# A change to a kernel

A Trainium2 kernel in Tile for eight cores. Each change is traced through the code before it is run; then its result is given, and at the end why.

## The inputs

From the reference program:

~~~python
D_MODEL = 1024
BATCH = 1
SEQ = 512
DEPTH = 1
MEM_LEN = 256
CHUNK = 128
A_GROUPS = 8
A_WIDTH = D_MODEL
A_GROUP_DIM = A_WIDTH // A_GROUPS
SB_HEADS = 8
SB_HEAD_DIM = D_MODEL // SB_HEADS
SB_WIDTH = SB_HEADS * SB_HEAD_DIM
Q_BLOCK = 128
MEM_HEADS = 4
MEM_HEAD_DIM = 128
MEM_WIDTH = MEM_HEADS * MEM_HEAD_DIM
N_EXPERTS = 64
TOP_K = 8
N_GROUPS = 8
TOPK_GROUPS = 4
EXPERT_HIDDEN = 256
SHARED_HIDDEN = 256
ROUTED_SCALE = 2.5
MOE_BLOCK = 256
LN_EPS = 1e-5
ALPHA = (2 * DEPTH) ** 0.25
BETA = (8 * DEPTH) ** -0.25
IN_WIDTH = 2 * A_WIDTH + 3 * SB_WIDTH + 2 * D_MODEL
kernel_name = "hybrid_gmlp_stickbreak_mem_moe_deepnorm"
~~~

The reference program's inputs, by name, type and shape, before any split over the cores:

~~~text
x: bfloat16 [1, 512, 1024]
mem: bfloat16 [1, 256, 1024]
ln_in_g: bfloat16 [1024]
ln_in_b: bfloat16 [1024]
w_in: bfloat16 [1, 1024, 7168]
b_in: bfloat16 [1, 7168]
ln_v_g: bfloat16 [1, 1024]
ln_v_b: bfloat16 [1, 1024]
w_spatial: bfloat16 [1, 8, 128, 128]
b_spatial: bfloat16 [1, 8, 128]
w_out: bfloat16 [1, 1024, 1024]
ln1_g: bfloat16 [1, 1024]
ln1_b: bfloat16 [1, 1024]
w_mem_q: bfloat16 [1, 1024, 512]
w_mem_kv: bfloat16 [1, 1024, 1024]
w_mem_o: bfloat16 [1, 512, 1024]
ln2_g: bfloat16 [1, 1024]
ln2_b: bfloat16 [1, 1024]
w_router: bfloat16 [1, 1024, 64]
router_bias: bfloat16 [1, 64]
w_exp_gate: bfloat16 [1, 64, 1024, 256]
w_exp_up: bfloat16 [1, 64, 1024, 256]
w_exp_down: bfloat16 [1, 64, 256, 1024]
w_sh_gate: bfloat16 [1, 1024, 256]
w_sh_up: bfloat16 [1, 1024, 256]
w_sh_down: bfloat16 [1, 256, 1024]
ln3_g: bfloat16 [1, 1024]
ln3_b: bfloat16 [1, 1024]
~~~

## The kernel

This version passes the check below.

~~~python
import contextlib
import concourse.bass as bass
from concourse import mybir
from concourse import masks
F32 = mybir.dt.float32
BF = mybir.dt.bfloat16
U32 = mybir.dt.uint32
I32 = mybir.dt.int32
AF = mybir.ActivationFunctionType
ALU = mybir.AluOpType
AX = mybir.AxisListType.X
CH = ("core_a", "core_b", "hbm")
GR = [list(range(8))]
ALPHA = 2.0 ** 0.25
EPS = 1e-5
BIG = 60000.0
INFLIGHT = 1280 * 1024
NW = 23
LNEXP = "natural_log_exp_and_others"
EXPTANH = "exp_and_others"
def input_shard_spec():
    return {
        "w_spatial": (None, CH, None, None),
        "b_spatial": (None, CH, None),
        "ln_v_g": (None, CH),
        "ln_v_b": (None, CH),
        "w_mem_kv": (None, None, CH),
        "w_exp_gate": (None, CH, None, None),
        "w_exp_up": (None, CH, None, None),
        "w_exp_down": (None, CH, None, None),
    }
def kernel(tc, ins, outs):
    nc = tc.nc
    with contextlib.ExitStack() as st:
        aps = {k: v[tuple(slice(None) for _ in v.shape)] for k, v in ins.items()}
        st.enter_context(tc.manual_schedule())
        _body(tc, nc, aps, outs[0], st)
def _body(tc, nc, ins, out, st):
    V, S, G, T = nc.vector, nc.scalar, nc.gpsimd, nc.tensor
    const = st.enter_context(tc.sbuf_pool(name="const", bufs=1))
    wts = st.enter_context(tc.sbuf_pool(name="wts", bufs=1))
    sb = st.enter_context(tc.sbuf_pool(name="sb", bufs=1))
    dram = st.enter_context(tc.tile_pool(name="dram", bufs=1, space=bass.MemoryType.DRAM))
    ps = st.enter_context(tc.psum_pool(name="ps", bufs=8))
    w4 = st.enter_context(tc.sbuf_pool(name="w4", bufs=NW))
    def psf(n=512):
        return ps.tile([128, n], F32, tag="ps", name="psf")
    def psb(n=1024):
        return ps.tile([128, n], BF, tag="ps", name="psb")
    def warm(n):
        p = psf()
        for _ in range(n):
            T.matmul(out=p[:].rearrange("p (a b) -> p a b", a=4), lhsT=ones[:], rhs=ones[:].unsqueeze(1).to_broadcast([128, 4, 128]), start=True, stop=True)
    def wtile(shape):
        return w4.tile(shape, BF, tag="w4", name="w4")
    X2d = dram.tile([640, 1024], BF, name="X2d")
    ACC = [dram.tile([640, 1024], BF, name="ACC%d" % i) for i in range(2)]
    allo = dram.tile([512, 1024], BF, name="allo")
    x = ins["x"][0]
    x_sb = sb.tile([128, 4, 1024], BF, tag="s8a", name="x_sb")
    for tt in range(4):
        nc.sync.dma_start(out=x_sb[:, tt, :], in_=x[tt * 128:(tt + 1) * 128, :])
    S.preload_act_table_set(LNEXP)
    ones = const.tile([128, 128], BF, name="ones")
    V.memset(ones[:], 1.0)
    neg1 = const.tile([128, 128], BF, name="neg1")
    V.memset(neg1[:], -1.0)
    ident = const.tile([128, 128], BF, name="ident")
    masks.make_identity(nc, ident[:])
    rows = const.tile([16, 128], BF, name="rows")
    for i, nm in enumerate(["ln_in_g", "ln_in_b"]):
        nc.gpsimd.dma_start(out=rows[8 * i:8 * i + 8, :], in_=ins[nm].rearrange("(k p) -> k p", p=128))
    rowsb = const.tile([8, 128], BF, name="rowsb")
    negL = const.tile([128, 128], BF, name="negL")
    G.affine_select(out=negL[:], in_=neg1[:], pattern=[[-1, 128]], compare_op=ALU.is_ge, fill=0.0, base=0, channel_multiplier=1)
    ust = const.tile([128, 128], BF, name="ust")
    G.affine_select(out=ust[:], in_=ones[:], pattern=[[1, 128]], compare_op=ALU.is_gt, fill=0.0, base=0, channel_multiplier=-1)
    ioti = const.tile([128, 128], I32, name="ioti")
    G.iota(ioti[:], pattern=[[1, 128]], base=0, channel_multiplier=0)
    pI = const.tile([128, 2], I32, name="pI")
    G.iota(pI[:, 0:1], pattern=[[0, 1]], base=0, channel_multiplier=1)
    halfr = const.tile([1, 128], BF, name="halfr")
    V.memset(halfr[:], 0.5)
    eps = const.tile([128, 1], F32, name="eps")
    V.memset(eps[:], EPS)
    pid = nc.partition_id()
    b_in7 = ins["b_in"][0].rearrange("(s n) -> s n", s=7)
    nc.gpsimd.dma_start(out=rowsb[0:7, :], in_=b_in7[:, bass.ds(pid * 128, 128)])
    nc.gpsimd.dma_start(out=rowsb[7:8, :], in_=ins["ln_v_g"])
    brow = const.tile([1, 2, 128], BF, name="brow")
    nc.gpsimd.dma_start(out=brow[:], in_=b_in7[1:5:3, bass.ds(pid * 128, 128)].unsqueeze(0))
    bsr = const.tile([1, 128], BF, name="bsr")
    nc.gpsimd.dma_start(out=bsr[:], in_=ins["b_spatial"][0])
    chain = []
    def big(out, in_):
        d = nc.sync.dma_start(out=out, in_=in_)
        size = 2
        for n in out.shape:
            size *= n
        total = size
        for prev, psize in reversed(chain):
            total += psize
            if total > INFLIGHT:
                tc.add_manual_dep(d.ins, prev.ins.name, mybir.DependencyInfo(mybir.DependencyClass.Sync, mybir.DependencyReason.DATA), reason="load order")
                break
        chain.append((d, size))
    xo = sb.tile([128, 512], BF, name="xo")
    memm = sb.tile([128, 4096], BF, tag="s8e", name="memm")
    mem_sb = memm[:, 0:2048].rearrange("p (m d) -> p m d", m=2)
    w_in = ins["w_in"][0]
    SEC = (1, 0, 3, 2, 4, 5, 6)
    win = [wtile([128, 8, 2, 128]) for _ in range(4)]
    def wsec(s, k):
        i = SEC.index(s)
        return win[i // 2][:, k, i % 2, :]
    big(out=mem_sb, in_=ins["mem"][0].rearrange("(m p) d -> p m d", p=128))
    for i, s_ in enumerate(SEC):
        nc.sync.dma_start(out=win[i // 2][:, :, i % 2, :], in_=w_in[:, bass.ds(pid * 128 + s_ * 1024, 128)].rearrange("(k p) n -> p k n", p=128))
    wsp = sb.tile([128, 128], BF, name="wsp")
    for h in range(2):
        nc.sync.dma_start(out=xo[h * 64:(h + 1) * 64, :], in_=x[bass.ds(pid * 64, 64), h * 512:(h + 1) * 512])
    nc.sync.dma_start(out=wsp[:], in_=ins["w_spatial"][0, 0])
    lvb = const.tile([128, 128], BF, name="lvb")
    nc.sync.dma_start(out=lvb[:], in_=ins["ln_v_b"][0].partition_broadcast(128))
    pairm = const.tile([128, 128], F32, name="pairm")
    for h in range(2):
        G.tensor_add(out=pairm[:, h * 64:(h + 1) * 64], in0=ident[:, 0:64], in1=ident[:, 64:128])
    G.tensor_scalar_mul(out=pairm[:], in0=pairm[:], scalar1=0.5)
    BCN = ["ln_in_g", "ln_in_b", "ln1_g", "ln1_b", "ln2_g", "ln2_b", "ln3_g", "ln3_b"]
    rows8 = const.tile([16, 512], BF, name="rows8")
    for v, nm in enumerate(BCN):
        src = ins[nm] if nm.startswith("ln_in") else ins[nm][0]
        nc.gpsimd.dma_start(out=rows8[2 * v:2 * v + 2, :], in_=src.rearrange("(h d) -> h d", h=2))
    pick8 = const.tile([16, 8, 2, 64], BF, name="pick8")
    G.memset(pick8[:], 1.0)
    G.affine_select(out=pick8[:], in_=pick8[:], pattern=[[-2, 8], [-1, 2], [0, 64]], compare_op=ALU.is_equal, fill=0.0, base=0, channel_multiplier=1)
    bc = {}
    def make_bc(nm, eng):
        v = BCN.index(nm)
        p = psf()
        T.matmul(out=p[:], lhsT=pick8[:, v, :, :].rearrange("r h t -> r (h t)"), rhs=rows8[:], start=True, stop=True)
        bc[nm] = const.tile([128, 512], BF, name="bc_" + nm)
        if eng is S:
            S.activation(out=bc[nm][:], in_=p[:], func=AF.Copy)
        else:
            V.tensor_copy(out=bc[nm][:], in_=p[:])
    wkv = wts.tile([128, 8, 128], BF, name="wkv")
    big(out=wkv[:], in_=ins["w_mem_kv"][0].rearrange("(k p) n -> p k n", p=128))
    wout, wmq, wmo = [], [], []
    for q in range(4):
        wout.append(wtile([128, 2, 1024]))
        big(out=wout[q][:], in_=ins["w_out"][0, q * 256:(q + 1) * 256, :].rearrange("(k p) n -> p k n", p=128))
    for q in range(2):
        wmq.append(wtile([128, 4, 512]))
        big(out=wmq[q][:], in_=ins["w_mem_q"][0, q * 512:(q + 1) * 512, :].rearrange("(k p) n -> p k n", p=128))
    for q in range(2):
        wmo.append(wtile([128, 2, 1024]))
        big(out=wmo[q][:], in_=ins["w_mem_o"][0, q * 256:(q + 1) * 256, :].rearrange("(k p) n -> p k n", p=128))
    wr = wts.tile([128, 8, 64], BF, name="wr")
    big(out=wr[:], in_=ins["w_router"][0].rearrange("(k p) n -> p k n", p=128))
    rbias = const.tile([64, 64], BF, name="rbias")
    big(out=rbias[:], in_=ins["router_bias"][0].partition_broadcast(64))
    zt = sb.tile([128, 1024], BF, tag="zt", name="zt")
    G.memset(zt[:], 0.0)
    big(out=X2d[512:640, :], in_=zt[:])
    wsg, wsu, wsd = wtile([128, 8, 256]), wtile([128, 8, 256]), wtile([128, 2, 1024])
    big(out=wsg[:], in_=ins["w_sh_gate"][0].rearrange("(k p) n -> p k n", p=128))
    big(out=wsu[:], in_=ins["w_sh_up"][0].rearrange("(k p) n -> p k n", p=128))
    big(out=wsd[:], in_=ins["w_sh_down"][0].rearrange("(k p) n -> p k n", p=128))
    def load_expert(e):
        g, u, d = wtile([128, 8, 256]), wtile([128, 8, 256]), wtile([128, 2, 1024])
        big(out=g[:], in_=ins["w_exp_gate"][0, e].rearrange("(k p) n -> p k n", p=128))
        big(out=u[:], in_=ins["w_exp_up"][0, e].rearrange("(k p) n -> p k n", p=128))
        big(out=d[:], in_=ins["w_exp_down"][0, e].rearrange("(k p) n -> p k n", p=128))
        return g, u, d
    def load_dyn(r):
        g, u, d = wtile([128, 8, 256]), wtile([128, 8, 256]), wtile([128, 2, 1024])
        big(out=g[:], in_=ins["w_exp_gate"][0][bass.ds(r, 1)].rearrange("o (k p) n -> p (o k) n", p=128))
        big(out=u[:], in_=ins["w_exp_up"][0][bass.ds(r, 1)].rearrange("o (k p) n -> p (o k) n", p=128))
        big(out=d[:], in_=ins["w_exp_down"][0][bass.ds(r, 1)].rearrange("o (k p) n -> p (o k) n", p=128))
        return g, u, d
    wexp = [load_expert(e) for e in range(3)]
    for i in range(10):
        big(out=ACC[i % 2][i // 2 * 128:(i // 2 + 1) * 128, :], in_=zt[:])
    wexp += [load_expert(e) for e in range(3, 8)]
    def rsqrt(rs, var):
        S.activation(out=rs, in_=var, func=AF.Ln, bias=eps[:rs.shape[0]])
        S.activation(out=rs, in_=rs, func=AF.Exp, scale=-0.5)
    xn = sb.tile([128, 4, 1024], BF, tag="s8b", name="xn")
    scr = sb.tile([128, 1024], BF, tag="f2a", name="scr")
    vac = sb.tile([128, 4, 4], F32, name="vac")
    def dve_stats(tt):
        stt = sb.tile([128, 2, 6], F32, tag="bnst", name="bnst", bufs=2)
        for h in range(2):
            V.bn_stats(out=stt[:, h, :], in_=x_sb[:, tt, h * 512:(h + 1) * 512])
        V.bn_aggr(out=vac[:, tt, 0:2], in_=stt[:])
    def norm(tt):
        V.tensor_scalar(out=xn[:, tt, :], in0=x_sb[:, tt, :], scalar1=vac[:, tt, 0:1], scalar2=vac[:, tt, 2:3], op0=ALU.subtract, op1=ALU.mult)
    pxt = [psb() for _ in range(4)]
    memT = memm[:, 2048:4096].rearrange("p (k m) -> p k m", k=8)
    mem_p = [psb() for _ in range(2)]
    def mem_t(k4):
        pt = mem_p[k4]
        for k in range(4):
            for m in range(2):
                T.transpose(out=pt[:, (k * 2 + m) * 128:(k * 2 + m + 1) * 128],
                            in_=mem_sb[:, m, (k4 * 4 + k) * 128:(k4 * 4 + k + 1) * 128], identity=ident[:])
    def mem_e(k4):
        pt = mem_p[k4]
        S.activation(out=memT[:, k4 * 4:k4 * 4 + 4, :].rearrange("p k m -> p (k m)"), in_=pt[:], func=AF.Copy)
    HPOS = {0: 0, 1: 1, 2: 2, 3: 3}
    xT = sb.tile([128, 8, 512], BF, tag="s8c", name="xT")
    def xev(hv):
        for k in (0, 4, 1, 5, 2, 6, 3, 7):
            src = pxt[hv * 2 + k // 4][:, (k % 4) * 256:(k % 4 + 1) * 256]
            dst = xT[:, k, hv * 256:(hv + 1) * 256]
            if k >= 4:
                S.activation(out=dst, in_=src, func=AF.Identity, bias=vec[:, 8 + k:9 + k], scale=vec[:, k:k + 1])
            else:
                V.tensor_scalar(out=dst, in0=src, scalar1=vec[:, k:k + 1], scalar2=vec[:, 8 + k:9 + k], op0=ALU.mult, op1=ALU.add)
    def xpt(tt):
        for k in range(8):
            c = (k % 4) * 256 + HPOS[tt] % 2 * 128
            T.transpose(out=pxt[HPOS[tt] // 2 * 2 + k // 4][:, c:c + 128], in_=xn[:, tt, k * 128:(k + 1) * 128], identity=ident[:])
    warm(12)
    vec = const.tile([128, 32], F32, name="vec")
    S.activation(out=scr[:], in_=x_sb[:, 1, :], func=AF.Copy, scale=1.0 / 1024, accum_out=vac[:, 1, 0:1])
    dve_stats(0)
    rsqrt(vac[:, 0, 2:3], vac[:, 0, 1:2])
    dve_stats(2)
    V.tensor_scalar_mul(out=vac[:, 1, 3:4], in0=vac[:, 1, 0:1], scalar1=-1.0 / 32)
    S.activation(out=scr[:], in_=x_sb[:, 1, :], func=AF.Square, scale=1.0 / 32, bias=vac[:, 1, 3:4], accum_out=vac[:, 1, 1:2])
    norm(0)
    rsqrt(vac[:, 1, 2:3], vac[:, 1, 1:2])
    rsqrt(vac[:, 2, 2:3], vac[:, 2, 1:2])
    xpt(0)
    dve_stats(3)
    rsqrt(vac[:, 3, 2:3], vac[:, 3, 1:2])
    pt = psb()
    T.transpose(out=pt[:, 0:16], in_=rows[:], identity=ident[0:16, 0:16])
    warm(2)
    mem_t(0)
    mem_t(1)
    norm(1)
    V.tensor_copy(out=vec[:, 0:16], in_=pt[:, 0:16])
    norm(2)
    norm(3)
    xpt(1)
    xpt(2)
    warm(2)
    xpt(3)
    xev(0)
    xev(1)
    warm(4)
    KORD = (0, 1, 2, 3, 4, 5, 6, 7)
    vb = sb.tile([128, 4, 128], BF, name="vb")
    va = sb.tile([128, 4, 128], F32, name="va")
    vst = sb.tile([128, 8], F32, name="vst")
    for tt in range(4):
        pv = psf()
        T.matmul(out=pv[:, 0:128], lhsT=ones[0:1, :], rhs=brow[:, 0, :], start=True, stop=False)
        for i, k in enumerate(KORD):
            T.matmul(out=pv[:, 0:128], lhsT=xT[:, k, tt * 128:(tt + 1) * 128], rhs=wsec(1, k), start=False, stop=(i == 7))
        S.activation(out=va[:, tt, :], in_=pv[:, 0:128], func=AF.Gelu)
        if 0 < tt < 3:
            mem_e(tt - 1)
        stt = sb.tile([128, 6], F32, tag="vst6", name="vst6", bufs=2)
        V.bn_stats(out=stt[:], in_=va[:, tt, :])
        V.bn_aggr(out=vst[:, 2 * tt:2 * tt + 2], in_=stt[:])
        V.scalar_tensor_tensor(out=vst[:, 2 * tt + 1:2 * tt + 2], in0=vst[:, 2 * tt:2 * tt + 1], scalar=vst[:, 2 * tt:2 * tt + 1],
                               in1=vst[:, 2 * tt + 1:2 * tt + 2], op0=ALU.mult, op1=ALU.add)
        if tt == 0:
            pt = psb()
            T.transpose(out=pt[:, 0:8], in_=rowsb[:], identity=ident[0:8, 0:8])
            V.tensor_copy(out=vec[:, 16:24], in_=pt[:, 0:8])
            hb = const.tile([128, 2], F32, name="hb")
            V.tensor_scalar_mul(out=hb[:], in0=vec[:, 21:23], scalar1=0.5)
    vsta = sb.tile([128, 8, 8], F32, name="vsta")
    kva = sb.tile([128, 8, 256], BF, tag="s8a", name="kva")
    mT = sb.tile([128, 8, 64], BF, name="mT")
    gl = sb.tile([128, 4, 8], F32, name="gl")
    xst = contextlib.ExitStack()
    cc = xst.enter_context(tc.collective(replica_groups=GR, shared_outs=[vsta[:], kva[:], mT[:], X2d[0:512, :], gl[:]], sems=5))
    r_v, r_kv, r_m, r_x, r_g = cc.sems
    cc.remote_dma_broadcast_einops(vsta[:], vst[:], remote_sem=r_v, repeat="R p f -> S p R f")
    cc.wait_inc(r_v, 16, acquire=[vsta[:]])
    def proj(s):
        p = psf()
        for i, k in enumerate(KORD):
            T.matmul(out=p[:], lhsT=wsec(s, k), rhs=xT[:, k, :], start=(i == 0), stop=(i == 7))
        return p
    iotf = const.tile([128, 128], BF, name="iotf")
    G.tensor_copy(out=iotf[:], in_=ioti[:])
    V.tensor_single_scalar(out=pI[:, 1:2], in_=pI[:, 0:1], scalar=15, op=ALU.bitwise_and)
    pF = const.tile([128, 2], F32, name="pF")
    G.tensor_copy(out=pF[:], in_=pI[:])
    phi = const.tile([128, 1], F32, name="phi")
    G.tensor_sub(out=phi[:], in0=pF[:, 0:1], in1=pF[:, 1:2])
    G.tensor_scalar_mul(out=phi[:], in0=phi[:], scalar1=4.0)
    dump = const.tile([128, 1], F32, name="dump")
    G.tensor_scalar_add(out=dump[:], in0=pF[:, 0:1], scalar1=512.0)
    ndump = const.tile([128, 1], F32, name="ndump")
    G.tensor_scalar_mul(out=ndump[:], in0=dump[:], scalar1=-1.0)
    tok2 = const.tile([128, 4, 2], F32, name="tok2")
    for a in range(4):
        G.tensor_copy(out=tok2[:, a, 0:1], in_=phi[:])
        G.tensor_scalar_add(out=tok2[:, a, 1:2], in0=pF[:, 1:2], scalar1=16.0 * a)
    r5 = sb.tile([128, 4, 8, 5], BF, name="r5")
    G.tensor_copy(out=r5[:, :, :, 0:2], in_=tok2[:].unsqueeze(2).to_broadcast([128, 4, 8, 2]))
    G.memset(r5[:, :, :, 4], 1.0)
    r5e = sb.tile([128, 2, 4, 5], BF, name="r5e")
    G.tensor_copy(out=r5e[:, :, :, 0:2], in_=tok2[:].unsqueeze(1).to_broadcast([128, 2, 4, 2]))
    G.memset(r5e[:, :, :, 4], 1.0)
    sl = sb.tile([128, 40], BF, name="sl")
    G.memset(sl[:, 32:40], 0.0)
    def own_stats(src):
        bs = sb.tile([128, 6], F32, tag="obs", name="obs", bufs=2)
        V.bn_stats(out=bs[:], in_=src)
        mv = sb.tile([128, 2], F32, tag="omv", name="omv", bufs=3)
        V.bn_aggr(out=mv[:], in_=bs[:])
        return mv
    def ln_own(src, big_op=None, mv=None):
        mv = mv or own_stats(src)
        pc = psf()
        T.matmul(out=pc[:, 0:2], lhsT=pairm[:], rhs=mv[:], start=True, stop=True)
        ms = sb.tile([128, 4], F32, tag="oms", name="oms", bufs=4)
        V.tensor_copy(out=ms[:, 0:2], in_=pc[:, 0:2])
        V.tensor_sub(out=ms[:, 2:3], in0=mv[:, 0:1], in1=pc[:, 0:1])
        if big_op is not None:
            big_op(ms[:, 0:1])
        V.scalar_tensor_tensor(out=ms[:, 1:2], in0=ms[:, 2:3], scalar=ms[:, 2:3], in1=ms[:, 1:2], op0=ALU.mult, op1=ALU.add)
        rsqrt(ms[:, 3:4], ms[:, 1:2])
        return ms[:, 0:1], ms[:, 3:4]
    pu = proj(0)
    gu = sb.tile([128, 512], F32, tag="f2a", name="gu")
    S.activation(out=gu[:], in_=pu[:], func=AF.Gelu, bias=vec[:, 16:17])
    S.preload_act_table_set(LNEXP)
    mvo = own_stats(xo[:])
    kT = sb.tile([128, 512], BF, name="kT")
    qT = sb.tile([128, 512], BF, name="qT")
    p = proj(3)
    V.tensor_scalar_add(out=kT[:], in0=p[:], scalar1=vec[:, 19:20])
    trin = const.tile([128, 128], BF, name="trin")
    V.tensor_scalar(out=trin[:], in0=ust[:], scalar1=1e30, scalar2=-1e30, op0=ALU.mult, op1=ALU.add)
    til = const.tile([128, 128], BF, name="til")
    V.tensor_scalar_mul(out=til[:], in0=negL[:], scalar1=-0.5)
    wsm = sb.tile([128, 128], BF, name="wsm")
    V.tensor_mul(out=wsm[:], in0=wsp[:], in1=til[:])
    p = proj(2)
    V.tensor_scalar(out=qT[:], in0=p[:], scalar1=vec[:, 18:19], scalar2=128.0 ** -0.5, op0=ALU.add, op1=ALU.mult)
    pt = psb()
    T.transpose(out=pt[:, 0:128], in_=wsm[:], identity=ident[:])
    wsT = sb.tile([128, 128], BF, name="wsT")
    V.tensor_copy(out=wsT[:], in_=pt[:, 0:128])
    NKB = [512 - 128 * kb for kb in range(4)]
    zs, exs, sps, ats = [], [], [], []
    spat = sb.tile([128, 8, 512], BF, tag="s8d", name="spat")
    for kb in range(4):
        n = NKB[kb]
        z = psf()
        T.matmul(out=z[:, 0:n], lhsT=kT[:, kb * 128:(kb + 1) * 128], rhs=qT[:, kb * 128:512], start=True, stop=True)
        zs.append(z)
    pvb = psf()
    for tt in range(4):
        c = slice(tt * 128, (tt + 1) * 128)
        T.matmul(out=pvb[:, c], lhsT=ones[0:1, :], rhs=brow[:, 1, :], start=True, stop=False)
        for i, k in enumerate(KORD):
            T.matmul(out=pvb[:, c], lhsT=xT[:, k, c], rhs=wsec(4, k), start=False, stop=(i == 7))
    pB = psf()
    T.matmul(out=pB[:, 0:128], lhsT=lvb[:], rhs=wsT[:], start=True, stop=False)
    T.matmul(out=pB[:, 0:128], lhsT=halfr[:], rhs=bsr[:], start=False, stop=True)
    B2 = sb.tile([128, 128], F32, name="B2")
    pga = proj(5)
    for kb in range(4):
        n = NKB[kb]
        ex = sb.tile([128, n], F32, tag="ex%d" % kb, name="ex")
        V.tensor_scalar_min(out=ex[:], in0=zs[kb][:, 0:n], scalar1=30.0)
        exs.append(ex)
    pgb = proj(6)
    vsum = sb.tile([128, 8], F32, name="vsum")
    V.tensor_reduce(out=vsum[:], in_=vsta[:].rearrange("p r c -> p c r"), axis=AX, op=ALU.add)
    vm = sb.tile([128, 4, 2], F32, name="vm")
    V.tensor_scalar_mul(out=vm[:].rearrange("p a b -> p (a b)"), in0=vsum[:], scalar1=0.125)
    vv = sb.tile([128, 4], F32, name="vv")
    V.tensor_mul(out=vv[:], in0=vm[:, :, 0], in1=vm[:, :, 0])
    V.tensor_sub(out=vv[:], in0=vm[:, :, 1], in1=vv[:])
    V.tensor_scalar_max(out=vv[:], in0=vv[:], scalar1=0.0)
    vr = sb.tile([128, 4], F32, name="vr")
    for kb in range(4):
        m = NKB[kb]
        S.activation(out=exs[kb][:], in_=exs[kb][:], func=AF.Exp)
        S.activation(out=exs[kb][:], in_=exs[kb][:], func=AF.Ln, bias=1.0)
        sp = spat[:, kb, :]
        V.tensor_tensor(out=sp[:, 0:m], in0=exs[kb][:], in1=zs[kb][:, 0:m], op=ALU.max)
        V.tensor_mul(out=sp[:, 0:128], in0=sp[:, 0:128], in1=ust[:])
        sps.append(sp)
        if kb == 1:
            rsqrt(vr[:], vv[:])
            vh = sb.tile([128, 4, 128], BF, name="vh")
            for tt in range(4):
                G.tensor_scalar(out=vh[:, tt, :], in0=va[:, tt, :], scalar1=vm[:, tt, 0:1], scalar2=vr[:, tt:tt + 1], op0=ALU.subtract, op1=ALU.mult)
    V.tensor_copy(out=B2[:], in_=pB[:, 0:128])
    S.preload_act_table_set(EXPTANH)
    ta = sb.tile([128, 512], F32, tag="f2b", name="ta")
    S.activation(out=ta[:], in_=pga[:], func=AF.Tanh, bias=hb[:, 0:1], scale=0.5)
    tb = sb.tile([128, 512], F32, tag="r2", name="tb")
    def lw(kb):
        n = NKB[kb]
        l = psf()
        T.matmul(out=l[:, 0:n], lhsT=kT[:, kb * 128:(kb + 1) * 128], rhs=qT[:, kb * 128:512], start=True, stop=False)
        T.matmul(out=l[:, 0:128], lhsT=ident[:], rhs=trin[:], start=False, stop=False)
        T.matmul(out=l[:, 0:n], lhsT=negL[:], rhs=sps[kb][:, 0:n], start=False, stop=(kb == 3))
        for kb2 in range(kb + 1, 4):
            o = (kb2 - kb) * 128
            T.matmul(out=l[:, o:n], lhsT=neg1[:], rhs=sps[kb2][:, 0:n - o], start=False, stop=(kb2 == 3))
        at = spat[:, 4 + kb, :]
        S.activation(out=at[:, 0:n], in_=l[:, 0:n], func=AF.Exp)
        ats.append(at)
    pm = psf()
    for tt in range(4):
        T.matmul(out=pm[:, tt * 128:(tt + 1) * 128], lhsT=vh[:, tt, :], rhs=wsT[:], start=True, stop=True)
    m2 = sb.tile([128, 512], F32, tag="m2", name="m2")
    V.scalar_tensor_tensor(out=m2[:].rearrange("p (a b) -> p a b", a=4), in0=pm[:].rearrange("p (a b) -> p a b", a=4), scalar=vec[:, 23:24],
                           in1=B2[:].unsqueeze(1).to_broadcast([128, 4, 128]), op0=ALU.mult, op1=ALU.add)
    V.tensor_mul(out=m2[:], in0=m2[:], in1=gu[:])
    V.tensor_scalar_mul(out=vb[:].rearrange("p a b -> p (a b)"), in0=pvb[:], scalar1=0.5)
    V.scalar_tensor_tensor(out=m2[:], in0=ta[:], scalar=1.0, in1=m2[:], op0=ALU.add, op1=ALU.mult)
    for kb in (0, 1, 2, 3):
        lw(kb)
        if kb == 1:
            S.activation(out=tb[:], in_=pgb[:], func=AF.Tanh, bias=hb[:, 1:2], scale=0.5)
    S.preload_act_table_set(LNEXP)
    m3 = sb.tile([128, 512], F32, tag="ex0", name="m3")
    mg = sb.tile([128, 512], BF, name="mg")
    for hv in range(2):
        py = psf()
        for kb in range(2 * hv + 2):
            o = max(kb * 128, hv * 256)
            T.matmul(out=py[:, o:hv * 256 + 256], lhsT=vb[:, kb, :], rhs=ats[kb][:, o - kb * 128:hv * 256 + 256 - kb * 128], start=(kb == 0), stop=(kb == 2 * hv + 1))
        c = slice(hv * 256, hv * 256 + 256)
        V.scalar_tensor_tensor(out=m3[:, c], in0=tb[:, c], scalar=1.0, in1=py[:, c], op0=ALU.add, op1=ALU.mult)
        V.tensor_add(out=mg[:, c], in0=m2[:, c], in1=m3[:, c])
    cc.remote_dma_broadcast_einops(mT[:], mg[:], remote_sem=r_m, rearrange="R c (S t) -> S c R t")
    kvs = sb.tile([128, 512], BF, name="kvs")
    pk = psf()
    for k in range(8):
        T.matmul(out=pk[:, 0:256], lhsT=wkv[:, k, :], rhs=memT[:, k, :], start=(k == 0), stop=(k == 7))
    pv = psf()
    for m in range(2):
        for k in range(8):
            T.matmul(out=pv[:, m * 128:(m + 1) * 128], lhsT=memT[:, k, m * 128:(m + 1) * 128], rhs=wkv[:, k, :], start=(k == 0), stop=(k == 7))
    V.tensor_copy(out=kvs[:, 0:256], in_=pk[:, 0:256])
    V.tensor_copy(out=kvs[:, 256:512], in_=pv[:, 0:256])
    pay = sb.tile([128, 256], BF, name="pay")
    V.tensor_copy(out=pay[:], in_=kvs[:, bass.ds((pid // 4) * 256, 256)])
    cc.remote_dma_broadcast_einops(kva[:], pay[:], remote_sem=r_kv, repeat="R p f -> S p R f")
    cc.wait_inc(r_m, 16, acquire=[mT[:]])
    cc.wait_inc(r_kv, 16, acquire=[kva[:]])
    mean, rs = ln_own(xo[:], mv=mvo)
    make_bc("ln_in_g", S)
    make_bc("ln_in_b", S)
    warm(4)
    xr = sb.tile([128, 512], F32, tag="b2", name="xr")
    V.scalar_tensor_tensor(out=xr[:], in0=xo[:], scalar=mean, in1=bc["ln_in_g"][:], op0=ALU.subtract, op1=ALU.mult)
    V.scalar_tensor_tensor(out=xr[:], in0=xr[:], scalar=rs, in1=bc["ln_in_b"][:], op0=ALU.mult, op1=ALU.add)
    make_bc("ln1_g", S)
    make_bc("ln1_b", S)
    make_bc("ln2_g", S)
    make_bc("ln2_b", S)
    make_bc("ln3_g", S)
    make_bc("ln3_b", S)
    warm(8)
    def own_T(src, name):
        dst = sb.tile([128, 4, 2, 64], BF, name=name)
        pt = psb()
        for kk in range(4):
            T.transpose(out=pt[:, kk * 128:(kk + 1) * 128], in_=src[:, kk * 128:(kk + 1) * 128], identity=ident[:])
        V.tensor_copy(out=dst[:].rearrange("p k h t -> p (k h t)"), in_=pt[:, 0:512])
        return dst
    HK = [(h, kk) for h in range(2) for kk in range(4)]
    p = psf()
    for k in range(8):
        for h in range(2):
            T.matmul(out=p[h * 64:(h + 1) * 64, :], lhsT=mT[:, k, :], rhs=wout[k // 2][:, k % 2, h * 512:(h + 1) * 512], start=(k == 0), stop=(k == 7))
    r1 = sb.tile([128, 512], F32, tag="r2", name="r1")
    V.scalar_tensor_tensor(out=r1[:], in0=xr[:], scalar=ALPHA, in1=p[:], op0=ALU.mult, op1=ALU.add)
    mean, rs = ln_own(r1[:], lambda mean: V.scalar_tensor_tensor(out=r1[:], in0=r1[:], scalar=mean, in1=bc["ln1_g"][:], op0=ALU.subtract, op1=ALU.mult))
    x1b = sb.tile([128, 512], BF, tag="h1", name="x1b", bufs=2)
    V.scalar_tensor_tensor(out=x1b[:], in0=r1[:], scalar=rs, in1=bc["ln1_b"][:], op0=ALU.mult, op1=ALU.add)
    x1T = own_T(x1b, "x1T")
    b1 = sb.tile([128, 512], F32, tag="b2", name="b1")
    V.scalar_tensor_tensor(out=b1[:], in0=r1[:], scalar=rs, in1=bc["ln1_b"][:], op0=ALU.mult, op1=ALU.add)
    pq = psf()
    for h in range(4):
        for k, (hf, kk) in enumerate(HK):
            T.matmul(out=pq[:, h * 64:(h + 1) * 64], lhsT=wmq[k // 4][:, k % 4, h * 128:(h + 1) * 128], rhs=x1T[:, kk, hf, :], start=(k == 0), stop=(k == 7))
    qm = sb.tile([128, 256], BF, name="qm")
    S.activation(out=qm[:], in_=pq[:, 0:256], func=AF.Copy, scale=128.0 ** -0.5)
    pl = psf()
    for g in range(2):
        for b in range(2):
            hh = 2 * g + b
            T.matmul(out=pl[b * 64:(b + 1) * 64, g * 256:(g + 1) * 256], lhsT=qm[:, hh * 64:(hh + 1) * 64], rhs=kva[:, hh, 0:256], start=True, stop=True)
    P = sb.tile([128, 2, 256], BF, tag="h1", name="P", bufs=2)
    mx = sb.tile([128, 2], F32, name="mx")
    sm = sb.tile([128, 2], F32, name="sm")
    V.tensor_reduce(out=mx[:], in_=pl[:].rearrange("p (h m) -> p h m", h=2), axis=AX, op=ALU.max, negate=True)
    for g in range(2):
        S.activation(out=P[:, g, :], in_=pl[:, g * 256:(g + 1) * 256], func=AF.Exp, bias=mx[:, g:g + 1], accum_out=sm[:, g:g + 1])
    rsm = sb.tile([128, 2], F32, name="rsm")
    V.reciprocal(out=rsm[:], in_=sm[:])
    for g in range(2):
        V.tensor_scalar_mul(out=P[:, g, :], in0=P[:, g, :], scalar1=rsm[:, g:g + 1])
    pt = psb()
    for g in range(2):
        for m in range(2):
            T.transpose(out=pt[:, (g * 2 + m) * 128:(g * 2 + m + 1) * 128], in_=P[:, g, m * 128:(m + 1) * 128], identity=ident[:])
    PT = sb.tile([128, 4, 2, 64], BF, name="PT")
    V.tensor_copy(out=PT[:].rearrange("p a b t -> p (a b t)"), in_=pt[:, 0:512])
    po = psf()
    for h in range(4):
        for m in range(2):
            T.matmul(out=po[:, h * 64:(h + 1) * 64], lhsT=kva[:, 4 + h, m * 128:(m + 1) * 128],
                     rhs=PT[:, (h // 2) * 2 + m, h % 2, :], start=(m == 0), stop=(m == 1))
    oT = sb.tile([128, 256], BF, name="oT")
    V.tensor_copy(out=oT[:], in_=po[:, 0:256])
    p = psf()
    for k in range(4):
        for h in range(2):
            T.matmul(out=p[h * 64:(h + 1) * 64, :], lhsT=oT[:, k * 64:(k + 1) * 64], rhs=wmo[k // 2][:, k % 2, h * 512:(h + 1) * 512], start=(k == 0), stop=(k == 3))
    r2 = sb.tile([128, 512], F32, tag="r2", name="r2")
    V.scalar_tensor_tensor(out=r2[:], in0=b1[:], scalar=ALPHA, in1=p[:], op0=ALU.mult, op1=ALU.add)
    mean, rs = ln_own(r2[:], lambda mean: V.scalar_tensor_tensor(out=r2[:], in0=r2[:], scalar=mean, in1=bc["ln2_g"][:], op0=ALU.subtract, op1=ALU.mult))
    x2b = sb.tile([128, 512], BF, tag="h1", name="x2b", bufs=2)
    V.scalar_tensor_tensor(out=x2b[:], in0=r2[:], scalar=rs, in1=bc["ln2_b"][:], op0=ALU.mult, op1=ALU.add)
    ix = cc.remote_dma_broadcast_einops(X2d[0:512, :], x2b[:], remote_sem=r_x, repeat="R (h t) d -> S (R t) (h d)", sizes={"h": 2})
    x2T = own_T(x2b, "x2T")
    pr = psf()
    for k, (hf, kk) in enumerate(HK):
        T.matmul(out=pr[0:64, 0:64], lhsT=x2T[:, kk, hf, :], rhs=wr[:, k, :], start=(k == 0), stop=(k == 7))
    sc = sb.tile([64, 64], F32, name="sc")
    S.activation(out=sc[:], in_=pr[0:64, 0:64], func=AF.Exp, scale=-1.0)
    V.tensor_scalar_add(out=sc[:], in0=sc[:], scalar1=1.0)
    V.reciprocal(out=sc[:], in_=sc[:])
    sel = sb.tile([64, 8, 8], F32, name="sel")
    V.tensor_add(out=sel[:].rearrange("p a b -> p (a b)"), in0=sc[:], in1=rbias[:])
    g8 = sb.tile([64, 8, 8], F32, name="g8")
    for g in range(8):
        V.max(out=g8[:, g, :], in_=sel[:, g, :])
    gs = sb.tile([64, 8], F32, name="gs")
    V.tensor_add(out=gs[:], in0=g8[:, :, 0], in1=g8[:, :, 1])
    gt = sb.tile([64, 8], F32, name="gt")
    V.max(out=gt[:], in_=gs[:])
    gm = sb.tile([64, 8], F32, name="gm")
    V.tensor_scalar(out=gm[:], in0=gs[:], scalar1=gt[:, 3:4], scalar2=-BIG, op0=ALU.is_lt, op1=ALU.mult)
    ss = sb.tile([64, 8, 8], F32, name="ss")
    V.tensor_tensor(out=ss[:], in0=sel[:], in1=gm[:].unsqueeze(2).to_broadcast([64, 8, 8]), op=ALU.add)
    e8 = sb.tile([64, 8], F32, name="e8")
    V.max(out=e8[:], in_=ss[:].rearrange("p a b -> p (a b)"))
    gw = sb.tile([64, 64], F32, name="gw")
    gsum = sb.tile([64, 1], F32, name="gsum")
    V.scalar_tensor_tensor(out=gw[:], in0=ss[:].rearrange("p a b -> p (a b)"), scalar=e8[:, 7:8], in1=sc[:], op0=ALU.is_ge, op1=ALU.mult, accum_out=gsum[:])
    grc = sb.tile([64, 1], F32, name="grc")
    V.reciprocal(out=grc[:], in_=gsum[:])
    V.tensor_scalar(out=gw[:], in0=gw[:], scalar1=grc[:], scalar2=2.5, op0=ALU.mult, op1=ALU.mult)
    ig = cc.remote_dma_broadcast_einops(gl[:], gw[:], remote_sem=r_g, rearrange="R (a b) (S e) -> S (R b) a e", sizes={"a": 4, "S": 8})
    cc.wait_inc(r_g, ig, acquire=[gl[:]])
    cc.wait_inc(r_x, ix, acquire=[X2d[0:512, :]])
    xst.close()
    def gateup(xs, n, wg, wu):
        pg = psf()
        for j, w in ((0, wg), (1, wg), (2, wu), (3, wu)):
            hc = j % 2
            for k in range(8):
                T.matmul(out=pg[:, j * n:(j + 1) * n], lhsT=w[:, k, hc * 128:(hc + 1) * 128], rhs=xs(k), start=(k == 0), stop=(k == 7))
        return pg
    def act_mul(pg, n):
        sg = sb.tile([128, 256], F32, tag="sg", name="sg", bufs=2)
        S.activation(out=sg[:, 0:2 * n], in_=pg[:, 0:2 * n], func=AF.Silu)
        hT = sb.tile([128, 2, 128], BF, tag="hT", name="hT", bufs=2)
        V.tensor_mul(out=hT[:, :, 0:n], in0=sg[:, 0:2 * n].rearrange("p (c n) -> p c n", c=2), in1=pg[:, 2 * n:4 * n].rearrange("p (c n) -> p c n", c=2))
        return hT
    pg_sh = gateup(lambda k: x2T[:, k % 4, k // 4, :], 64, wsg, wsu)
    b3 = sb.tile([128, 512], F32, tag="b2", name="b3")
    V.scalar_tensor_tensor(out=b3[:], in0=r2[:], scalar=rs, in1=bc["ln2_b"][:], op0=ALU.mult, op1=ALU.add)
    hT_sh = act_mul(pg_sh, 64)
    p_sh = psf()
    for c in range(2):
        for h in range(2):
            T.matmul(out=p_sh[h * 64:(h + 1) * 64, :], lhsT=hT_sh[:, c, 0:64], rhs=wsd[:, c, h * 512:(h + 1) * 512], start=(c == 0), stop=(c == 1))
    V.scalar_tensor_tensor(out=b3[:], in0=b3[:], scalar=ALPHA, in1=p_sh[:], op0=ALU.mult, op1=ALU.add)
    redo = sb.tile([128, 8, 512], BF, tag="s8d", name="redo")
    rede = sb.tile([128, 8, 512], BF, tag="s8f", name="rede")
    o8 = sb.tile([128, 8, 512], BF, tag="s8e", name="o8")
    cc = xst.enter_context(tc.collective(replica_groups=GR, shared_outs=[redo[:], rede[:], o8[:]], sems=5))
    r_ao, *r_ae, r_o0, r_o1 = cc.sems
    V.tensor_single_scalar(out=sl[:, 0:32], in_=gl[:].rearrange("p a e -> p (a e)"), scalar=0.0, op=ALU.is_gt)
    pp = psf()
    T.matmul(out=pp[:, 0:40], lhsT=ust[:], rhs=sl[:], start=True, stop=False)
    for i in range(1, 5):
        T.matmul(out=pp[:, 8 * i:40], lhsT=ones[:], rhs=sl[:, 0:40 - 8 * i], start=False, stop=(i == 4))
    mb = sb.tile([128, 32], F32, name="mb")
    V.tensor_scalar(out=mb[:], in0=sl[:, 0:32], scalar1=-BIG, scalar2=BIG, op0=ALU.mult, op1=ALU.add)
    V.tensor_copy(out=r5[:, :, :, 2], in_=gl[:])
    V.tensor_tensor(out=r5[:, :, :, 3], in0=gl[:], in1=r5[:, :, :, 2], op=ALU.subtract)
    pos = sb.tile([128, 4, 8], F32, name="pos")
    V.tensor_add(out=pos[:].rearrange("p a e -> p (a e)"), in0=mb[:], in1=pp[:, 0:32])
    def onehot(poscol, off, n):
        Sa = sb.tile([128, 128], BF, tag="Sa", name="Sa", bufs=12)
        if off == 0:
            V.tensor_scalar(out=Sa[:, 0:n], in0=iotf[:, 0:n], scalar1=poscol, scalar2=None, op0=ALU.is_equal)
        else:
            V.tensor_scalar(out=Sa[:, 0:n], in0=iotf[:, 0:n], scalar1=float(off), scalar2=poscol, op0=ALU.add, op1=ALU.is_equal)
        return Sa
    def hots(blocks):
        return [[onehot(pc(a), off, n) for a in range(4)] for pc, rc, off, n in blocks]
    def slots(blocks, hot=None):
        m = len(blocks)
        hot = hot or hots(blocks)
        pi = psf()
        for i, (pc, rc, off, n) in enumerate(blocks):
            for a in range(4):
                T.matmul(out=pi[0:n, 5 * i:5 * i + 5], lhsT=hot[i][a][:, 0:n], rhs=rc(a), start=(a == 0), stop=(a == 3))
        p5 = pi[0:n, 0:5 * m].rearrange("p (m c) -> p m c", c=5)
        q = sb.tile([128, 8, 5], F32, tag="q", name="q", bufs=6)
        V.tensor_copy(out=q[0:n, 0:m, :], in_=p5)
        t = sb.tile([128, 2, 8], F32, tag="qt", name="qt", bufs=6)
        V.tensor_scalar(out=t[0:n, 0, 0:m], in0=q[0:n, 0:m, 4], scalar1=ndump[0:n], scalar2=dump[0:n], op0=ALU.mult, op1=ALU.add)
        V.tensor_add(out=t[0:n, 1, 0:m], in0=q[0:n, 0:m, 0], in1=q[0:n, 0:m, 1])
        idx = sb.tile([128, 8], U32, tag="idx", name="idx", bufs=6)
        V.tensor_add(out=idx[0:n, 0:m], in0=t[0:n, 0, 0:m], in1=t[0:n, 1, 0:m])
        gt_ = sb.tile([128, 8], F32, tag="gtt", name="gtt", bufs=6)
        V.tensor_add(out=gt_[0:n, 0:m], in0=q[0:n, 0:m, 2], in1=q[0:n, 0:m, 3])
        return [(idx[0:n, i:i + 1], gt_[0:n, i:i + 1]) for i in range(m)]
    xga = sb.tile([128, 4, 1024], BF, tag="s8a", name="xga")
    xgb = sb.tile([128, 4, 1024], BF, tag="s8b", name="xgb")
    xgc = sb.tile([128, 4, 1024], BF, tag="s8c", name="xgc")
    xgs = [xga[:, i, :] for i in range(4)] + [xgb[:, i, :] for i in range(4)] + [xgc[:, 0, :]]
    def gather(b, idx, n=128):
        G.indirect_dma_start(out=xgs[b][0:n], out_offset=None, in_=X2d[:, :], in_offset=bass.IndirectOffsetOnAxis(ap=idx, axis=0))
    def xpose(b, src, n=128):
        xgT = xgc[:, 1 + b % 3, :].rearrange("p (k n) -> p k n", k=8)
        for hv in range(2):
            pt = psb()
            p3 = pt[:, 0:512].rearrange("p (k n) -> p k n", k=4)
            for k in range(4):
                T.transpose(out=p3[:, k, 0:n], in_=xgs[src][0:n, (hv * 4 + k) * 128:(hv * 4 + k + 1) * 128], identity=ident[0:n, 0:n])
            if hv == 0:
                V.tensor_copy(out=xgT[:, 0:4, 0:n], in_=p3[:, :, 0:n])
            else:
                S.activation(out=xgT[:, 4:8, 0:n], in_=p3[:, :, 0:n], func=AF.Copy)
        return xgT
    def down(b, hT, wd, idx, gate, n=128, odd=0):
        y = xgs[b % 9]
        for h in range(2):
            p = psf()
            for c in range(2):
                T.matmul(out=p[0:n, :], lhsT=hT[:, c, 0:n], rhs=wd[:, c, h * 512:(h + 1) * 512], start=(c == 0), stop=(c == 1))
            if h == 0:
                S.activation(out=y[0:n, 0:512], in_=p[0:n, :], func=AF.Copy, scale=gate)
            else:
                V.tensor_scalar_mul(out=y[0:n, 512:1024], in0=p[0:n, :], scalar1=gate)
        G.indirect_dma_start(out=ACC[odd][:, :], out_offset=bass.IndirectOffsetOnAxis(ap=idx, axis=0), in_=y[0:n, :], in_offset=None, compute_op=ALU.add)
    def blk(e):
        return (lambda a, e=e: pos[:, a, e:e + 1], lambda a, e=e: r5[:, a, e, :], 0, 128)
    ids = slots([blk(0)])
    gather(0, ids[0][0])
    warm(5)
    ids += slots([blk(1), blk(2)])
    gather(1, ids[1][0])
    gather(2, ids[2][0])
    warm(5)
    ids += slots([blk(3), blk(4)])
    for e in range(3, 5):
        gather(e, ids[e][0])
    xts, hts = {}, {}
    NB = [128] * 8 + [64]
    def gu(b):
        n = NB[b]
        pg = gateup(lambda k, t=xts[b]: t[:, k, 0:n], n, wexp[b][0], wexp[b][1])
        hts[b] = act_mul(pg, n)
    warm(2)
    xts[0] = xpose(0, 0)
    gu(0)
    xts[1] = xpose(1, 1)
    cnt = sb.tile([128, 8], F32, name="cnt")
    V.tensor_copy(out=cnt[:], in_=pp[:, 32:40])
    c8 = sb.tile([128, 8], F32, name="c8")
    V.max(out=c8[:], in_=cnt[:])
    i8 = sb.tile([128, 8], U32, name="i8")
    V.max_index(out=i8[:], in_max=c8[:], in_values=cnt[:])
    ex0 = nc.values_load(i8[0:1, 0:1], engines=[mybir.EngineType.SP], min_val=0, max_val=7)
    wexp.append(load_dyn(ex0))
    i8f = sb.tile([128, 8], F32, name="i8f")
    V.tensor_copy(out=i8f[:], in_=i8[:])
    eh = sb.tile([128, 2, 8], F32, name="eh")
    pe = sb.tile([128, 2, 4], F32, name="pe")
    tmp48 = sb.tile([128, 4, 8], F32, name="tmp48")
    ge = sb.tile([128, 2, 4], F32, name="ge")
    def pick(i):
        V.tensor_scalar(out=eh[:, i, :], in0=iotf[:, 0:8], scalar1=i8f[:, i:i + 1], scalar2=None, op0=ALU.is_equal)
        eb = eh[:, i, :].unsqueeze(1).to_broadcast([128, 4, 8])
        V.tensor_mul(out=tmp48[:], in0=pos[:], in1=eb)
        V.tensor_reduce(out=pe[:, i, :], in_=tmp48[:], axis=AX, op=ALU.add)
        V.tensor_mul(out=tmp48[:], in0=gl[:], in1=eb)
        V.tensor_reduce(out=ge[:, i, :], in_=tmp48[:], axis=AX, op=ALU.add)
        V.tensor_copy(out=r5e[:, i, :, 2], in_=ge[:, i, :])
        V.tensor_tensor(out=r5e[:, i, :, 3], in0=ge[:, i, :], in1=r5e[:, i, :, 2], op=ALU.subtract)
    def blk2(i, off, n):
        return (lambda a: pe[:, i, a:a + 1], lambda a: r5e[:, i, a, :], off, n)
    gu(1)
    for n in range(9):
        if n == 3:
            pick(0)
        if n < 4:
            late = [blk(5 + n) if n < 3 else blk2(0, 128, 64)]
            hot = hots(late)
        if n + 2 < 9:
            xts[n + 2] = xpose(n + 2, n + 2, NB[n + 2])
        if n == 0:
            down(n, hts[n], wexp[n][2], *ids[n], NB[n], n % 2)
        elif n == 7:
            down(n, hts[n], wexp[n][2], *ids[n], NB[n], n % 2)
            gu(n + 1)
        else:
            if n + 1 < 9:
                gu(n + 1)
            down(n, hts[n], wexp[n][2], *ids[n], NB[n], n % 2)
        if n < 4:
            ids += slots(late, hot)
            gather(n + 5, ids[n + 5][0], NB[n + 5])
        if n == 4:
            cc2 = sb.tile([128, 2], F32, name="cc2")
            c1m = sb.tile([128, 2], F32, name="c1m")
            V.tensor_scalar_add(out=c1m[:, 0:1], in0=c8[:, 0:1], scalar1=-64.0)
            V.tensor_scalar_add(out=c1m[:, 1:2], in0=c8[:, 0:1], scalar1=-128.0)
            V.tensor_tensor(out=cc2[:], in0=c8[:, 1:3], in1=c1m[:], op=ALU.max)
            cci = sb.tile([128, 2], I32, name="cci")
            V.tensor_copy(out=cci[:], in_=cc2[:])
            pick(1)
    c2v = nc.values_load(cci[0:1, 0:1], min_val=-200, max_val=512)
    c3v = nc.values_load(cci[0:1, 1:2], min_val=-200, max_val=512)
    ex1 = nc.values_load(i8[0:1, 1:2], engines=[mybir.EngineType.SP], min_val=0, max_val=7)
    def one(b, bl, w):
        n = bl[3]
        (ig_,) = slots([bl])
        gather(b % 8, ig_[0], n)
        xt = xpose(b, b % 8, n)
        pg = gateup(lambda k: xt[:, k, 0:n], n, w[0], w[1])
        down(b, act_mul(pg, n), w[2], *ig_, n)
    ob = sb.tile([128, 2, 256], BF, tag="h1", name="ob", bufs=2)
    clr = G.memset(ob[:], 0.0)
    ia = cc.remote_dma_broadcast_einops(redo[:], ACC[1][0:512, :], remote_sem=r_ao, rearrange="R (S t) (h d) -> S (h t) R d", sizes={"h": 2})
    tc.add_manual_dep(cc.last_trigger.ins, clr.ins.name, mybir.DependencyInfo(mybir.DependencyClass.Sync, mybir.DependencyReason.DATA), reason="store first")
    with tc.If(c2v > 128):
        one(0, blk2(0, 192, 64), load_dyn(ex0))
        one(1, blk2(1, 128, 128), load_dyn(ex1))
        with tc.If(c3v > 128):
            V.tensor_add(out=eh[:, 0, :], in0=eh[:, 0, :], in1=eh[:, 1, :])
            V.tensor_scalar(out=tmp48[:], in0=pos[:], scalar1=256.0, scalar2=BIG, op0=ALU.is_lt, op1=ALU.mult)
            V.tensor_mul(out=tmp48[:], in0=tmp48[:], in1=eh[:, 0, :].unsqueeze(1).to_broadcast([128, 4, 8]))
            V.tensor_add(out=pos[:], in0=pos[:], in1=tmp48[:])
            n = 2
            for e in range(8):
                w = load_dyn(e)
                for j in range(1, 4):
                    one(n, (lambda a, e=e: pos[:, a, e:e + 1], lambda a, e=e: r5[:, a, e, :], 128 * j, 128), w)
                    n += 1
    av = ACC[0][0:512, :].rearrange("t (h j d) -> t j h d", h=2, j=2)
    redv = rede[:].rearrange("p r (j d) -> p r j d", j=2)
    ihs = []
    for j in range(2):
        ihs.append(cc.remote_dma_broadcast_einops(redv[:, :, j, :], av[:, j], remote_sem=r_ae[j], rearrange="R (S t) h d -> S (h t) R d"))
    S.preload_act_table_set(LNEXP)
    cc.wait_inc(r_ao, ia, acquire=[redo[:]])
    warm(5)
    pj = [psf(), psf()]
    for j in range(2):
        for r in range(8):
            T.matmul(out=pj[j][:, 0:256], lhsT=ident[:], rhs=redo[:, r, j * 256:(j + 1) * 256], start=(r == 0), stop=False)
    st3 = sb.tile([128, 2, 6], F32, name="st3")
    for j in range(2):
        cc.wait_inc(r_ae[j], ihs[j], acquire=[redv[:, :, j, :]])
        for r in range(8):
            T.matmul(out=pj[j][:, 0:256], lhsT=ident[:], rhs=redv[:, r, j, :], start=False, stop=(r == 7))
        bj = b3[:, j * 256:(j + 1) * 256]
        V.tensor_add(out=bj, in0=bj, in1=pj[j][:, 0:256])
        V.bn_stats(out=st3[:, j, :], in_=bj)
    mv3 = sb.tile([128, 2], F32, name="mv3")
    V.bn_aggr(out=mv3[:], in_=st3[:])
    mean, rs = ln_own(b3[:], lambda mean: V.scalar_tensor_tensor(out=b3[:], in0=b3[:], scalar=mean, in1=bc["ln3_g"][:], op0=ALU.subtract, op1=ALU.mult), mv3)
    o8v = o8[:].rearrange("p r (j d) -> p r j d", j=2)
    incs = []
    for j, r_o in enumerate((r_o0, r_o1)):
        V.scalar_tensor_tensor(out=ob[:, j, :], in0=b3[:, j * 256:(j + 1) * 256], scalar=rs, in1=bc["ln3_b"][:, j * 256:(j + 1) * 256], op0=ALU.mult, op1=ALU.add)
        incs.append(cc.remote_dma_broadcast_einops(o8v[:, :, j, :], ob[:, j, :], remote_sem=r_o, repeat="R p d -> S p R d"))
    for j, r_o in enumerate((r_o0, r_o1)):
        cc.wait_inc(r_o, incs[j], acquire=[o8v[:, :, j, :]])
        for h in range(2):
            (nc.sync if h == 0 else nc.scalar).dma_start(
                out=out[0].rearrange("(r t) d -> t r d", t=64)[:, :, h * 512 + j * 256:h * 512 + (j + 1) * 256],
                in_=o8v[h * 64:(h + 1) * 64, :, j, :])
    xst.close()
~~~

## The check

Each version is built for the chip and then run in the instruction-level simulator with its race detector on. The run must end, and the outputs must be finite and agree with the reference within bounds. A version can fail by a data race, a semaphore race, a deadlock, NaN or inf, wrong values, a read of memory that it has not written, or a refusal by the build. The simulator fills memory that was never written with NaN and refuses most reads of bytes that still belong to an earlier tile. Tile gives a tile its slot at its first write; tiles of one tag take their slots in the order in which the code first writes them, while other ready work may be reordered; a deadlock over slots is found when the kernel is built.

## Change 1, to the kernel above

~~~diff
--- before.py
+++ after.py
@@ -2,6 +2,8 @@
 import concourse.bass as bass
 from concourse import mybir
 from concourse import masks
+from concourse.libnrt import PhysicalAddress, logical_to_physical_core_id
+from concourse.replica_groups import get_dma_mask_from_physical
 F32 = mybir.dt.float32
 BF = mybir.dt.bfloat16
 U32 = mybir.dt.uint32
@@ -790,12 +792,19 @@
     V.bn_aggr(out=mv3[:], in_=st3[:])
     mean, rs = ln_own(b3[:], lambda mean: V.scalar_tensor_tensor(out=b3[:], in0=b3[:], scalar=mean, in1=bc["ln3_g"][:], op0=ALU.subtract, op1=ALU.mult), mv3)
     o8v = o8[:].rearrange("p r (j d) -> p r j d", j=2)
-    incs = []
-    for j, r_o in enumerate((r_o0, r_o1)):
-        V.scalar_tensor_tensor(out=ob[:, j, :], in0=b3[:, j * 256:(j + 1) * 256], scalar=rs, in1=bc["ln3_b"][:, j * 256:(j + 1) * 256], op0=ALU.mult, op1=ALU.add)
-        incs.append(cc.remote_dma_broadcast_einops(o8v[:, :, j, :], ob[:, j, :], remote_sem=r_o, repeat="R p d -> S p R d"))
-    for j, r_o in enumerate((r_o0, r_o1)):
-        cc.wait_inc(r_o, incs[j], acquire=[o8v[:, :, j, :]])
+    for j in range(2):
+        V.scalar_tensor_tensor(out=o8v[:, 0, j, :], in0=b3[:, j * 256:(j + 1) * 256], scalar=rs, in1=bc["ln3_b"][:, j * 256:(j + 1) * 256], op0=ALU.mult, op1=ALU.add)
+    for arm in tc.SwitchCoreId([mybir.EngineType.Pool], n=128):
+        rank = arm.logical % 8
+        phys = [logical_to_physical_core_id(arm.logical - rank + r, arm.node_id_4) for r in range(8)]
+        to = PhysicalAddress.from_phys(phys[0], node_id=arm.node_id_4)
+        for j, r_o in enumerate((r_o0, r_o1)):
+            if rank:
+                cc.remote_dma(o8v[:, rank, j, :], o8v[:, 0, j, :], remote_sem=r_o, pid=to.pnc, routing_id=to.rid,
+                              dma_engine_mask=get_dma_mask_from_physical(phys[rank], phys[0]))
+            else:
+                cc.wait_inc(r_o, sum(get_dma_mask_from_physical(p, phys[0]).bit_count() for p in phys[1:]), acquire=[o8v[:, 1:8, j, :]])
+    for j in range(2):
         for h in range(2):
             (nc.sync if h == 0 else nc.scalar).dma_start(
                 out=out[0].rearrange("(r t) d -> t r d", t=64)[:, :, h * 512 + j * 256:h * 512 + (j + 1) * 256],
~~~

### Trace

1. The diff, hunk by hunk.
   - Imports: `PhysicalAddress`, `logical_to_physical_core_id` and `get_dma_mask_from_physical` are added.
   - The loop that wrote `ob[:, j, :]` and broadcast it into `o8v[:, :, j, :]` is removed, with `incs`.
   - The two `cc.wait_inc(r_o, incs[j], acquire=[o8v[:, :, j, :]])` are removed.
   - A loop now writes `o8v[:, 0, j, :]` with VectorE on every core.
   - A `tc.SwitchCoreId` on Pool with n=128 arms is added. In an arm with nonzero rank, two `cc.remote_dma` calls send `o8v[:, 0, j, :]` to slot `rank` of rank 0. In the rank 0 arm, two waits acquire `o8v[:, 1:8, j, :]`.
   - The four output DMAs stay as they were and run on every core.

2. The new VectorE write. `o8` is `[128, 8, 512]` BF. Viewed as `p r (j d)`, `o8v[:, 0, j, :]` is `[128, 256]`, bytes 0 to 511 of each partition for j=0 and 512 to 1023 for j=1, less the boundary. The inputs are `b3` in F32, the scalar `rs` of shape `[128, 1]` and `bc["ln3_b"]` in BF. All are in SBUF and start at partition 0, so the quadrant warning of the Trainium skill's VectorE page does not apply. The write is legal.

3. `ob` after the change. It is still allocated and cleared by `clr = G.memset(ob[:], 0.0)`, and the manual dependency from `cc.last_trigger.ins` to `clr` remains. Nothing reads it now. The dependency orders the clear against the broadcast of `ACC[1]` as before. No problem follows.

4. Could slot 0 be overwritten by a peer? The destination is `o8v[:, rank, j, :]` with rank 1 to 7, so slot 0 of rank 0 is written only by its own VectorE. Rank 1 lands in slot 1, rank 4 in slot 4, rank 7 in slot 7. The seven slots are disjoint, and the two j halves are disjoint. No two writes meet.

5. Could a peer write rank 0's slot before `memm` is finished there? `o8` has tag `s8e`, which `memm` held (4096 BF elements, 8192 bytes, the same size as `o8`). `memm` is last read for `pk` and `pv`, from `memT`. A peer reaches its send only after its `cc.wait_inc(r_ao, ...)` and `r_ae` waits, which need rank 0's sends of `ACC`. Those sends follow rank 0's gathers from `X2d`, which follow the wait on `r_x` and so the whole attention part with `kva`. That dependency puts the last use of `memm` on rank 0 ahead of any arrival.

6. Source readiness. `cc.remote_dma` on Pool reads `o8v[:, 0, j, :]`, written by VectorE. It is an ordinary tile access inside an arm, traced by Tile, which supplies the wait. The change leaves no raw same-queue assumption here.

7. The semaphore count on rank 0. For each j, seven senders each use the mask `get_dma_mask_from_physical(phys[rank], phys[0])`, and rank 0 waits for the sum of the bit counts of the same masks with p running over `phys[1:]`. Sender and waiter name the same pair in the same order, so seven masks are counted on both sides. The removed form waited on an amount returned by the broadcast. With two-bit masks the new sum would be 14. How `cc.remote_dma` increments is not printed. `r_o0` and `r_o1` remain separate, so j=0 arrivals cannot satisfy the j=1 wait. On ranks 1 to 7 nothing is sent to these semaphores and nothing waits on them. No cycle appears: the senders do not wait on rank 0's wait.

8. The consumers on rank 0. The output DMAs read `o8v[h * 64:(h + 1) * 64, :, j, :]`, all eight slots, for h 0 and 1. Slot 0 comes from VectorE, slots 1 to 7 from the acquire in the Pool arm. Rank 0's rows are therefore complete, with r as the row block and t as the partition within the half, matching `(r t) d -> t r d`.

9. The consumers on ranks 1 to 7. Do their output DMAs read only what was written? Those DMAs stand outside the switch, after the loop, in `for j in range(2): for h in range(2):`, so core 5 issues them too. On core 5, who writes slots 1 to 7 of its `o8`?
   - VectorE writes slot 0 only.
   - Its `cc.remote_dma` targets `to.pnc`, which is `phys[0]`, so its destination is core 0's memory and not its own slot 5.
   - No peer targets core 5, since every arm builds `to` from `phys[0]`.
   - The removed `remote_dma_broadcast_einops(o8v[:, :, j, :], ...)` was the only line that filled those slots on every core.

   So seven of eight slots, 7 x 1024 = 7168 bytes per partition, are read on core 5 with nothing written under the name `o8`. The same holds for cores 1 to 7.

10. What those bytes contain. The slot of tag `s8e` held `memm`, fully written by the load of `mem_sb` and by `mem_e`. The unwritten slots of `o8` thus hold bytes of an earlier tile, exactly the read that the simulator refuses. Building does not expose it necessarily.

11. Could those reads be harmless because only core 0's output is compared? The printed lines do not say which cores' outputs are compared. Even then the read itself happens on cores 1 to 7 on every schedule, and the refusal is of the read, not of the result. If those outputs are compared, core 5 also puts its own rows at row block 0, where rank 0's belong, which would be wrong values later.

12. Weighing. The sends, slots, counts and source ordering hold as far as printed. The certain fault is in the unchanged output DMAs, which on seven cores now read slots that only a removed broadcast had filled. That read comes before any comparison, so the forecast is a refused read of another tile's leftover bytes. The remaining doubt is whether the simulator's tracking counts the whole tile as owned after the first write to slot 0, with only rank 0's output compared.

Verdict before the run: it reads memory that it has not written, or goes out of bounds (chance of passing: 30 in 100).

### Result

The version read memory that it had not written, or went out of bounds.

~~~text
concourse.bass_interp.WorkerFailure: Worker process crashed during simulation: 2 (exit code 1), 3 (exit code 1), 4 (exit code 1), 5 (exit code 1), 6 (exit code 1), 7 (exit code 1), 8 (exit code 1)
Worker 2 raised RuntimeError: Attempt to read data for sbuf tensor o8_1063 (id: 172) accessed memory that's potentially conflicting with
- memm_162 (line 110, id: 21)
(The other workers' errors are in this exception's `raised`, and on stderr.)
~~~

## Trying a fix

Step 9 found this fault and step 10 its bytes. The message's `o8_1063` is `o8`, and `memm_162` is the earlier holder of tag `s8e`. Workers 2 to 8 match ranks 1 to 7, whose output DMAs read slots that nothing there filled; only rank 0 should issue them.

~~~diff
--- before.py
+++ after.py
@@ -795,5 +795,5 @@
     for j in range(2):
         V.scalar_tensor_tensor(out=o8v[:, 0, j, :], in0=b3[:, j * 256:(j + 1) * 256], scalar=rs, in1=bc["ln3_b"][:, j * 256:(j + 1) * 256], op0=ALU.mult, op1=ALU.add)
-    for arm in tc.SwitchCoreId([mybir.EngineType.Pool], n=128):
+    for arm in tc.SwitchCoreId([mybir.EngineType.Pool, mybir.EngineType.SP, mybir.EngineType.Activation], n=128):
         rank = arm.logical % 8
         phys = [logical_to_physical_core_id(arm.logical - rank + r, arm.node_id_4) for r in range(8)]
@@ -805,8 +805,7 @@
             else:
                 cc.wait_inc(r_o, sum(get_dma_mask_from_physical(p, phys[0]).bit_count() for p in phys[1:]), acquire=[o8v[:, 1:8, j, :]])
-    for j in range(2):
-        for h in range(2):
-            (nc.sync if h == 0 else nc.scalar).dma_start(
-                out=out[0].rearrange("(r t) d -> t r d", t=64)[:, :, h * 512 + j * 256:h * 512 + (j + 1) * 256],
-                in_=o8v[h * 64:(h + 1) * 64, :, j, :])
+                for h in range(2):
+                    (nc.sync if h == 0 else nc.scalar).dma_start(
+                        out=out[0].rearrange("(r t) d -> t r d", t=64)[:, :, h * 512 + j * 256:h * 512 + (j + 1) * 256],
+                        in_=o8v[h * 64:(h + 1) * 64, :, j, :])
     xst.close()
~~~

Ranks 1 to 7 no longer read slots 1 to 7, while rank 0 still waits for each half before its two stores. The switch now names SP and Activation, which issue those stores. Two risks remain: the count of increments per `cc.remote_dma`, which no run has yet confirmed, and a comparison that might demand `out` from every core. The second would defeat any gather to one rank. Chance of passing: 66 in 100.

The patched version passed the check.

The run confirms that the guarded stores pass and that the outputs compared do not need ranks 1 to 7 to store `out`; the patched version was not run on a chip. The patch cures the fault: the unfilled slots are no longer read. It gives up any `out` on those ranks and brings SP and Activation into the switch. That workers 2 to 8 are ranks 1 to 7 is likely, not printed.

## Why change 1 failed

The deciding rule, that most reads of bytes that still belong to an earlier tile are refused, comes from the check. Before the change, `cc.remote_dma_broadcast_einops(o8v[:, :, j, :], ...)` filled all eight slots on every core, and each core's waits covered them. A chip would likely read stale SBUF there without an error and ranks 1 to 7 would store it to `out`, with rank 0's rows intact (not run on a chip).

The trace in hindsight. The forecast before the run was right. Step 9 decided it, and step 10 named the leftover tile.

Step 7, "nothing waits on them", is false: in the failing version the output DMAs after the join wait on every core for the largest arm total, and the join pads the others. Step 5, "only after its `cc.wait_inc(r_ao, ...)`", is false as worded: that call holds nothing; the matmul reads of `redo` and `redv` wait, and the send depends on them through `b3`.

The sum of 14 in step 7 and the tracing claim in step 6 rest on unprinted lines. The result settles the doubt of step 12. The misplaced rows of step 11 are gone from the patched version, where ranks 1 to 7 store nothing to `out`.

To carry over. When a broadcast to all cores becomes a send to one core, check every later read of the receiving buffer that still runs on the other cores: all bytes that it touches there must have been written under the buffer's own name, by that core or by a peer, or it must run only on the core that receives.
